# A change to a kernel

A Trainium2 kernel in raw Bass. Each change is traced through the code before it is run; then its result is given, and at the end why.

## The inputs

From the reference program:

~~~python
D_MODEL = 1024
BATCH = 1
SEQ = 256
DEPTH = 1
CHUNK = 64
Q_BLOCK = 128
EPS = 1e-6
DIFF_HEADS = 8
DIFF_DH = 64
DIFF_W = DIFF_HEADS * 2 * DIFF_DH
CH_HEADS = 8
CH_DH = 64
CH_W = CH_HEADS * CH_DH
CH_LEFT = 8
REL_CLIP = 128
PEER_HEADS = 8
PEER_NKEYS = 128
PEER_NEXP = PEER_NKEYS * PEER_NKEYS
PEER_DKEY = 128
PEER_TOPK = 16
PEER_BLOCK = 128
IN_SIZES = (DIFF_W, DIFF_W, DIFF_W, CH_W, CH_W, CH_W, D_MODEL, D_MODEL)
IN_COLS = sum(IN_SIZES)
IN_SPLITS = tuple(int(s) for s in np.cumsum(IN_SIZES)[:-1])
D_MIX = D_MODEL
D_LRU = D_MIX // 2
LRU_BLOCKS = 8
LRU_BLOCK = D_LRU // LRU_BLOCKS
CONV_WIDTH = 4
LRU_C = 8.0
N_HEADS = 8
N_KV_HEADS = 2
GQA_GROUP = N_HEADS // N_KV_HEADS
HEAD_DIM = (D_MIX - D_LRU) // N_HEADS
D_ATTN = N_HEADS * HEAD_DIM
WINDOW = 128
BLOCK_Q = 128
D_FF = 2816
RMS_EPS = 1e-6
D_IN = 2 * D_LRU + (N_HEADS + 2 * N_KV_HEADS) * HEAD_DIM
MASK_VALUE = -1e30
_drawn_inputs = setup_inputs
def setup_inputs(seed=0):
    out = dict(first_inputs(seed))
    for name, value in second_inputs(seed + 1).items():
        if name != "x":
            out[name + "_2"] = value
    return out
def setup_inputs(seed=0):
    import zlib
    import numpy as np
    out = dict(_drawn_inputs(seed))
    spreads = {}
    factors = {'b_gate': 8.0,
     'diff_lk1': 2.829,
     'diff_lq2': 2.92,
     'diff_subln_w': 4.194,
     'chunk_rel_bias': 5.658,
     'norm2_w': 8.0,
     'peer_wq': 2.976,
     'peer_keys': 2.977,
     'peer_u': 3.327,
     'peer_v': 2.956,
     'conv_b_2': 3.366,
     'b_rg_2': 42.749,
     'b_ig_2': 22.072,
     'sinks_2': 2.871,
     'ffn2_post_g_2': 3.737}
    for name, (base, spread) in spreads.items():
        noise = np.random.default_rng([zlib.crc32(name.encode()), seed]).standard_normal(out[name].shape)
        drawn = base * np.exp(spread * noise) if base else spread * noise
        out[name] = __import__('jax').numpy.asarray(drawn.astype(out[name].dtype))
    for name, factor in factors.items():
        out[name] = (out[name] * factor).astype(out[name].dtype)
    return out
~~~

## The kernel

This version passes the check below. Parts that the changes do not touch are left out, as marked.

~~~python
import numpy as np
import concourse.bass as bass
import concourse.mybir as mybir
from contextlib import ExitStack
F32 = mybir.dt.float32
F32R = mybir.dt.float32r
BF16 = mybir.dt.bfloat16
I32 = mybir.dt.int32
U32 = mybir.dt.uint32
ALU = mybir.AluOpType
ACT = mybir.ActivationFunctionType
AX = mybir.AxisListType
P = 128
T = 256
TT = T // P
D = 1024
KD = D // P
# ... lines 18 to 20 left out
PEER_H, NKEY, TOPK = 8, 128, 16
D_FF = 2816
FT = D_FF // P
LT = 4
CONV = 4
MASKED = -1e30
LAM_INIT = 0.8 - 0.6
CW = 2048
RAW = 2
RING = 4
AHEAD = RING - 1
# ... lines 32 to 34 left out
CH = {}
NCH = 0
for _name, _n in _sizes:
    CH[_name] = NCH
# ... lines 39 to 42 left out
UN = {}
_n0 = 0
for _name, _n in _usizes:
    UN[_name] = _n0
# ... lines 47 to 53 left out
SPREAD_U = 24
# ... lines 55 to 62 stand in the diff
        def sem(name):
            return ctx.enter_context(nc.semaphore(name))
        def sb(name, shape, dt=F32, at=ctx):
            return at.enter_context(nc.sbuf_tensor(name, shape, dt))
        raw = sb("raw", [P, RAW, CW])
        wh = sb("wh", [P, RING, CW], F32R)
        wl = sb("wl", [P, RING, CW], F32R)
# ... lines 70 to 76 stand in the diff
        nd = sb("nd", [P, T], at=st)
# ... lines 78 to 84 left out
        ssq = sb("ssq", [P, TT])
# ... lines 86 to 89 left out
        rstd = sb("rstd", [P, TT])
        st = ExitStack()
        y = sb("y", [P, TT, D], at=st)
        junk = sb("junk", [P, D], at=st)
        st1 = ExitStack()
        gate = sb("gate", [P, 16, T], at=st1)
# ... lines 96 to 100 left out
        bgate = sb("bgate", [P, 16], at=st1)
# ... lines 102 to 111 left out
        qkT = sb("qkT", [P, 24, T], at=st2)
# ... lines 113 to 123 left out
        st1 = ExitStack()
# ... lines 125 to 145 left out
        st1 = ExitStack()
# ... lines 147 to 152 left out
        st1 = ExitStack()
# ... lines 154 to 159 left out
        y_again = sb("y_again", [P, TT, D], at=st)
        junk_again = sb("junk_again", [P, D], at=st)
        st1 = ExitStack()
        fh = sb("fh", [P, FT, T], F32R, at=st1)
# ... lines 164 to 169 stand in the diff
        gl = sb("gl", [P, LT, T], at=st1)
        q2T = sb("q2T", [P, 5, T], at=st1)
        v2 = sb("v2", [P, TT, P], at=st1)
# ... lines 173 to 177 left out
        hs = sb("hs", [P, LT, T], at=st1)
# ... lines 179 to 185 stand in the diff
        wv = sb("wv", [P, T], at=st1)
# ... lines 187 to 200 left out
        hidden = nc.dram_tensor("hidden", (NKEY // 2, P, 2 * T), F32, kind="Internal").ap()
        gates = nc.dram_tensor("gates", (NKEY // 2, P, 2 * T), F32, kind="Internal").ap()
# ... lines 203 to 226 stand in the diff
        rb_ok = sem("rb_ok")
# ... lines 228 to 265 left out
        pool_c = sem("pool_c")
        hd_g = sem("hd_g")
        hd_m = sem("hd_m")
        a_h = sem("a_h")
# ... lines 270 to 275 stand in the diff
        ls_z = sem("ls_z")
# ... lines 277 to 287 left out
        block = ctx.enter_context(nc.Block())
# ... lines 289 to 295 stand in the diff
                sp.wait_ge(w_low, c - RAW + 1)
                sp.dma_start(raw[:, slot, :],
                             stream[bass.ds(c, 1)].rearrange("a p n -> p (a n)")).then_inc(raw_in[slot], 16)
# ... lines 299 to 304 left out
            for tt in range(TT):
                sp.wait_ge(r_ok, LAST_R + tt + 1)
                sp.dma_start(out[tt * P:tt * P + P, :], resid[:, tt, :]).then_inc(x_out, 16)
            sp.wait_ge(x_out, 32)
# ... lines 309 to 329 stand in the diff
            pool.dma_start(bgate[:, :], A["b_gate"]).then_inc(par1, 16)
            pool.dma_start(rb[:, :, :], A["rel"]).then_inc(rb_in, 16)
            pool.wait_ge(rb_in, 16)
# ... lines 333 to 339 stand in the diff
                    pool.wait_ge(at_b, 2 * h - 2)
# ... lines 341 to 343 left out
            pool.dma_start(keysT[:, :, :], A["keys"]).then_inc(keys_in, 16)
# ... lines 345 to 400 left out
            with pool.Fori(1, 15) as i:
                for j in range(4):
# ... lines 403 to 413 stand in the diff
            pool.dma_start(sinkb[:, :, :], A["sinks"].to_broadcast([P, 8])
                           .rearrange("p (a b) -> p a b", a=4)).then_inc(par2, 16)
            pool.wait_ge(pool_c, 2 + 2)
            for g, name in enumerate(("w_rg", "w_ig")):
                for r in range(2):
                    pool.dma_start(bd[SUB * r:SUB * r + SUB, g, :, SUB * r:SUB * r + SUB],
                                   A[name][r]).then_inc(par2, 16)
            pool.affine_select(out=m2[:, :], in_=m2[:, :], compare_op=ALU.is_ge, fill=MASKED,
                               base=P, pattern=[[-1, T]], channel_multiplier=1).then_inc(pool_c, 1)
# ... lines 423 to 429 stand in the diff
            def split(c, slot):
                act.wait_ge(raw_in[slot % RAW], arrived(c, slot))
                if not isinstance(c, int) or c >= RING:
                    act.wait_ge(c_done, c - RING + 1)
                act.copy(wh[:, slot, :], raw[:, slot % RAW, :]).then_inc(w_high, 1)
# ... lines 435 to 437 left out
            def ahead(c):
                if isinstance(c, int) and c + AHEAD < NCH:
                    split(c + AHEAD, (c + AHEAD) % RING)
            def ahead_at(c, cmod):
                split(c + AHEAD, (cmod + AHEAD) % RING)
            nt = [0]
            def transposed(dh, dl, tiles, to=0, bank=acc):
                for g in range(tiles // 2):
                    act.wait_ge(t_ps, nt[0] + 1)
                    act.copy(dh[:, to + 2 * g:to + 2 * g + 2, :],
                             bank[:, g, :].rearrange("p (a b) -> p a b", a=2)).then_inc(t_high, 1)
                    nt[0] += 1
            def read_acc(dst, stage, banks=4):
# ... lines 451 to 499 stand in the diff
# ... lines 500 to 505 left out
            def attention(count, n0, sb_, pb_, pt_, mx_, r_, rr_, blocks_of, out_of, sink=False, beside=None):
# ... lines 507 to 542 left out
                output(count - 2)
# ... lines 544 to 569 stand in the diff
                act.copy(pqT[:, 2 * u:2 * u + 2, :],
                         ub[:, (UN["wq"] + u) % 2, :].rearrange("p (a b) -> p a b", a=2)).then_inc(u_free, 1)
# ... lines 572 to 625 left out
            with act.Fori(0, 15) as i:
                for j in range(4):
# ... lines 628 to 645 stand in the diff
                    for j in range(2, 6):
                        hidden(i * 4 + (C + j), C + j, i * 4 + (U + j), U + j, i * 4 + (nf + j), j % 2)
# ... lines 648 to 679 stand in the diff
                src = (ub, mb)[t // 2][:, t % 2, :]
# ... lines 681 to 694 left out
            transposed(xh, xl, 4, to=4, bank=ub)
# ... lines 696 to 703 stand in the diff
            def link(ins):
                steps[0] += 1
                ins.then_inc(dve, 1)
                v.wait_ge(dve, steps[0])
            def low(c, slot):
                v.wait_ge(w_high, c + 1)
                v.tensor_tensor(wl[:, slot, :], raw[:, slot % RAW, :], wh[:, slot, :].bitcast(F32),
                                ALU.subtract).then_inc(w_low, 1)
            def ahead(c):
                if c + AHEAD < NCH:
                    low(c + AHEAD, (c + AHEAD) % RING)
            def ahead_at(c, cmod):
                low(c + AHEAD, (cmod + AHEAD) % RING)
# ... lines 717 to 724 left out
            def rms(src, dst, scratch, factor=1.0, width=D):
# ... lines 726 to 731 left out
                if factor != 1.0:
# ... lines 733 to 742 stand in the diff
                v.wait_ge(wb_used, n + 1)
            nt = [0]
# ... lines 745 to 782 stand in the diff
                    next_resid(v.scalar_tensor_tensor(resid[:, tt, :], scratch[:, tt, :], rstd[:, tt:tt + 1],
                                                      resid[:, tt, :], ALU.mult, ALU.add))
                v.wait_ge(r_ok, nr[0])
            def transposed(dh, dl, tiles, to=0, bank=acc):
                for g in range(tiles // 2):
                    v.wait_ge(t_high, nt[0] + 1)
                    v.tensor_tensor(dl[:, to + 2 * g:to + 2 * g + 2, :],
                                    bank[:, g, :].rearrange("p (a b) -> p a b", a=2),
# ... lines 791 to 801 stand in the diff
            v.wait_ge(par1, 48)
            for k in range(2):
# ... lines 804 to 814 stand in the diff
            link(v.tensor_tensor(lams[:, 4:5], lams[:, 3:4], lams[:, 2:3], ALU.subtract))
# ... lines 816 to 843 left out
            def heads_norm(n):
# ... lines 845 to 857 left out
                elif n in (21, 22):
# ... lines 859 to 863 left out
                    ins.then_inc(t_in, 1)
            first_bias(0)
            for n in range(24):
                if n + 1 < 24:
# ... lines 868 to 881 stand in the diff
                n = UN["bd"] + u
                v.wait_ge(c_done, CH["bd"] + u + 1)
                v.tensor_tensor(mg[:, 2 * u:2 * u + 2, :], ub[:, n % 2, :].rearrange("p (a b) -> p a b", a=2),
                                gate[:, 2 * u:2 * u + 2, :], ALU.mult).then_inc(u_free, 1)
# ... lines 886 to 903 left out
            def add_acc(stage):
                v.wait_ge(c_done, CH[stage] + dict(_sizes)[stage])
                for tt in range(TT):
# ... lines 907 to 914 stand in the diff
# ... lines 915 to 1020 left out
# ... lines 1021 to 1060 stand in the diff
                    lamc = cols[:, 7, :]
# ... lines 1062 to 1079 left out
            def convolve(t):
# ... lines 1081 to 1083 left out
                for w in range(1, CONV):
                    ins = v.scalar_tensor_tensor(xc[:, t, :], xin[:, t, w:w + T], cols[:, w, t:t + 1],
                                                 xc[:, t, :], ALU.mult, ALU.add)
# ... lines 1087 to 1094 stand in the diff
                    convolve(u - 3)
# ... lines 1096 to 1102 left out
            def win_weights(n):
# ... lines 1104 to 1106 left out
                if n >= 4:
# ... lines 1108 to 1114 stand in the diff
                v.wait_ge(rg_sb, t + 1)
                ins = v.tensor_scalar(la[:, t, :], gr[:, t, :], lsg[:, 3, t:t + 1], None, ALU.mult)
            ins.then_inc(la_ok, 1)
            def lru_beside(n):
# ... lines 1119 to 1126 left out
                elif n == 4:
                    v.wait_ge(mu_ok, 1)
                    link(v.tensor_tensor(gi[:, :, :], gi[:, :, :], th[:, :, :], ALU.mult))
                    for t in range(2):
                        ins = v.tensor_tensor_scan(hs[:, t, :], la[:, t, :], gi[:, t, :], 0.0, ALU.mult, ALU.add)
                elif n == 5:
# ... lines 1133 to 1139 stand in the diff
            for n in range(8):
# ... lines 1141 to 1159 left out
            transposed(xh, xl, 4, to=4, bank=ub)
# ... lines 1161 to 1172 stand in the diff
                pe.wait_ge(t_in, nin[0])
                if nt[0]:
                    pe.wait_ge(t_low, nt[0])
                for g in range(tiles // 2):
                    for k in range(2):
                        for tt in range(TT):
                            col = (2 * g + k) * P
                            last = pe.transpose(bank[:, g, k * T + tt * P:k * T + tt * P + P],
                                                src[:, tt, col:col + P], ident[:, :])
                    last.then_inc(t_ps, 1)
                    nt[0] += 1
            def three(dst, stand, move, first, last):
                (sh, sl), (mh, ml) = stand, move
                pe.matmul(dst, sh, mh, start=first, stop=False)
                pe.matmul(dst, sh, ml, start=False, stop=False)
# ... lines 1188 to 1195 stand in the diff
                                 (sh[:, k, :], sl[:, k, :]), k == 0, k == kt - 1)
# ... lines 1197 to 1203 left out
            def unit_chunk(c, cmod, u, umod, tiles=2, fresh=False):
                pe.wait_ge(w_low, c + 1)
                unit(cmod % RING, u, umod % 2, tiles=tiles, fresh=fresh).then_inc(c_done, 1)
            def acc_chunk(c, cmod, sh, sl, k0, first, last, width=2):
                pe.wait_ge(w_low, c + 1)
                slot = cmod % RING
                for k in range(4 // width):
                    for tt in range(TT):
                        for nb in range(width):
                            o = (k * width + nb) * 512
                            tok = slice(tt * P, tt * P + P)
                            ins = three(acc[:, tt * width + nb, :],
                                        (sh[:, k0 + k, tok], sl[:, k0 + k, tok]),
# ... lines 1217 to 1225 stand in the diff
                acc_chunk(CH["vd"] + k, CH["vd"] + k, xh, xl, 2 * k, k == 0, k == 3)
# ... lines 1227 to 1299 left out
            for c in range(CH["bc"], CH["bc"] + 2):
# ... lines 1301 to 1304 left out
                last.then_inc(c_done, 1)
# ... lines 1306 to 1312 stand in the diff
            pe.wait_ge(keys_in, 16)
# ... lines 1314 to 1369 left out
            with pe.Fori(1, 15) as i:
                for j in range(4):
# ... lines 1372 to 1392 stand in the diff
            for tt in range(TT):
# ... lines 1394 to 1421 left out
            transpose(o2[:, :, :, :].rearrange("p a b c -> p a (b c)"), 4, bank=ub)
# ... lines 1423 to 1429 stand in the diff
# ... lines 1430 to 1442 left out
        "qk": chunks(tiles(np.concatenate([qd, kd, qc, kc], axis=1))),
        "vd": wide(vd), "vc": wide(vc), "gate": chunks(tiles(gates)),
        "bd": chunks(tiles(n["w_branch_diff"][0])), "bc": chunks(tiles(n["w_branch_chunk"][0])),
# ... lines 1446 to 1452 left out
        gu = tiles(n[f"{b}_w_gu_2"][0]).reshape(2, FT, P, D).transpose(1, 2, 0, 3).reshape(FT, P, CW)
# ... lines 1454 to 1468 left out
    A = {
# ... lines 1470 to 1477 left out
        "w_rg": n["w_rg_2"][0].reshape(LT, 2, SUB, SUB).transpose(1, 2, 0, 3),
# ... lines 1479 to 1484 stand in the diff
    return {k: np.ascontiguousarray(a) for k, a in A.items()}
# ... lines 1486 to 1490 left out
    A = {k: nc.dram_tensor(f"in_{k}", a.shape, mybir.dt.from_np(a.dtype), kind="ExternalInput").ap()
         for k, a in arrays.items()}
# ... lines 1493 to 1496 left out
~~~

## The check

Each version is built for the chip and then run in the instruction-level simulator with its race detector on. The run must end, and the outputs must be finite and agree with the reference within bounds. A version can fail by a data race, a semaphore race, a deadlock, NaN or inf, wrong values, a read of memory that it has not written, or a refusal by the build. The simulator fills memory that was never written with NaN and refuses most reads of bytes that still belong to an earlier tile.

## Change 1, to the kernel above

~~~diff
--- before.py
+++ after.py
@@ -55,8 +55,8 @@
 BODY = 12
 def groups_at(j):
     return range(4 * (j // 3) + j % 3, 4 * (j // 3) + j % 3 + (2 if j % 3 == 2 else 1))
-NORMS = ["norm1_w", "norm2_w", "final_norm_w", "ffn1_pre_g_2", "ffn1_post_g_2", "mix_pre_g_2",
-         "g_attn", "mix_post_g_2", "ffn2_pre_g_2", "ffn2_post_g_2"]
+NORMS = ["final_norm_w", "ffn1_post_g_2", "g_attn", "mix_post_g_2", "ffn2_post_g_2"]
+PRE = ["norm1_w", "norm2_w", "ffn1_pre_g_2", "mix_pre_g_2", "ffn2_pre_g_2"]
 def build_program(nc, A, out):
     ctx = ExitStack()
     with ctx:
@@ -70,7 +70,11 @@
         resid = sb("resid", [P, TT, D])
         xh = sb("xh", [P, KD, T], F32R)
         xl = sb("xl", [P, KD, T], F32R)
-        wb = sb("wb", [P, 2, D])
+        wb = sb("wb", [P, D])
+        wcol = sb("wcol", [P, len(PRE), KD])
+        rt = sb("rt", [P, T])
+        dg = sb("dg", [P, TT, P])
+        ones = sb("ones", [P, P])
         ident = sb("ident", [P, P])
         iota = sb("iota", [P, NKEY])
         st = ExitStack()
@@ -164,6 +168,7 @@
         fl = sb("fl", [P, FT, T], F32R, at=st1)
         fs = sb("fs", [P, 2, T], at=st1)
         ff = sb("ff", [P, 2, T], at=st1)
+        fg = sb("fg", [P, 2, 2, T], at=st1)
         st1.close()
         st1 = ExitStack()
         xin = sb("xin", [P, LT, CONV - 1 + T], at=st1)
@@ -179,7 +184,6 @@
         bd = sb("bd", [P, 2, LT, P], at=st1)
         cols = sb("cols", [P, 9, LT], at=st1)
         lsg = sb("lsg", [P, 6, LT], at=st1)
-        ones = sb("ones", [P, P], at=st1)
         m2 = sb("m2", [P, T], at=st1)
         sinkb = sb("sinkb", [P, 4, 2], at=st1)
         o2 = sb("o2", [P, TT, 4, P], at=st1)
@@ -203,24 +207,34 @@
         acc = ctx.enter_context(nc.psum_tensor("acc", [P, 4, 512], F32))
         ub = ctx.enter_context(nc.psum_tensor("ub", [P, 2, 512], F32))
         mb = ctx.enter_context(nc.psum_tensor("mb", [P, 2, 512], F32))
+        def turned(k, u):
+            return (acc[:, k, 0:T] if k < 4 else mb[:, k - 4, 0:T] if k < 6 else
+                    ub[:, 1 - u % 2, (k - 6) * T:(k - 5) * T])
         raw_in = [sem(f"raw_in{k}") for k in range(RAW)]
         w_high = sem("w_high")
         w_low = sem("w_low")
         c_done = sem("c_done")
         u_free = sem("u_free")
         c_read = sem("c_read")
+        n_ps = sem("n_ps")
+        n_high = sem("n_high")
+        n_low = sem("n_low")
+        dg_ok = sem("dg_ok")
+        sc_ps = sem("sc_ps")
+        col_in = sem("col_in")
+        g_bias = sem("g_bias")
+        gl_ok = sem("gl_ok")
         t_in = sem("t_in")
         t_ps = sem("t_ps")
         t_high = sem("t_high")
         t_low = sem("t_low")
-        wb_in = [sem(f"wb_in{k}") for k in range(2)]
+        wb_in = sem("wb_in")
         wb_used = sem("wb_used")
-        x_in = sem("x_in")
+        x_in = [sem(f"x_in{k}") for k in range(TT)]
         x_out = sem("x_out")
         r_ok = sem("r_ok")
         sq_ok = sem("sq_ok")
         half_ok = sem("half_ok")
-        rs_ok = sem("rs_ok")
         consts = sem("consts")
         par1 = sem("par1")
         rb_in = sem("rb_in")
@@ -270,6 +284,7 @@
         a_l = sem("a_l")
         f_s = sem("f_s")
         f_f = sem("f_f")
+        f_h = sem("f_h")
         f_l = sem("f_l")
         v2_sb = sem("v2_sb")
         x2_sb = sem("x2_sb")
@@ -289,7 +304,8 @@
         @block.sync
         def _(sp):
             stream = A["wstream"]
-            sp.dma_start(resid[:, :, :], A["x"].rearrange("(a p) d -> p a d", p=P)).then_inc(x_in, 16)
+            for tt in range(TT):
+                sp.dma_start(resid[:, tt, :], A["x"][tt * P:tt * P + P, :]).then_inc(x_in[tt], 16)
             for c in range(RAW):
                 sp.dma_start(raw[:, c, :], stream[c]).then_inc(raw_in[c % RAW], 16)
             def load(c, slot):
@@ -309,21 +325,21 @@
         @block.gpsimd
         def _(pool):
             def load_wb(n):
-                if n >= 2:
-                    pool.wait_ge(wb_used, n - 1)
+                if n >= 1:
+                    pool.wait_ge(wb_used, n)
                 a = A[NORMS[n]]
                 w = a.shape[1]
-                pool.dma_start(wb[:, n % 2, 0:w], a.to_broadcast([P, w])).then_inc(wb_in[n % 2], 16)
-            load_wb(0)
-            load_wb(1)
+                pool.dma_start(wb[:, 0:w], a.to_broadcast([P, w])).then_inc(wb_in, 16)
+            pool.dma_start(wcol[:, :, :], A["wcols"]).then_inc(col_in, 16)
             pool.memset(ident[:, :], 0.0).then_inc(pool_c, 1)
+            pool.memset(ones[:, :], 1.0).then_inc(consts, 1)
+            pool.wait_ge(pool_c, 1)
+            pool.affine_select(out=ident[:, :], in_=ident[:, :], compare_op=ALU.not_equal, fill=1.0,
+                               base=0, pattern=[[-1, P]], channel_multiplier=1).then_inc(consts, 1)
             pool.iota(iota[:, :], [[1, NKEY]], base=0, channel_multiplier=0,
                       allow_small_or_imprecise_dtypes=True).then_inc(consts, 1)
             pool.iota(ndi[:, :], [[1, T]], base=-P, channel_multiplier=-1,
                       allow_small_or_imprecise_dtypes=True).then_inc(consts, 1)
-            pool.wait_ge(pool_c, 1)
-            pool.affine_select(out=ident[:, :], in_=ident[:, :], compare_op=ALU.not_equal, fill=1.0,
-                               base=0, pattern=[[-1, P]], channel_multiplier=1).then_inc(consts, 1)
             pool.dma_start(lq[:, :, :], A["lq"].to_broadcast([P, 4 * SUB])
                            .rearrange("p (a b) -> p a b", a=4)).then_inc(par1, 16)
             pool.dma_start(subw[:, :], A["subln"].to_broadcast([P, P])).then_inc(par1, 16)
@@ -333,7 +349,7 @@
             pool.tensor_scalar(rb[:, :, :], rb[:, :, :], 8.0, None, ALU.mult).then_inc(pool_c, 1)
             pool.wait_ge(pool_c, 2)
             pool.memset(rb[0:SUB, :, T - SUB:T], MASKED).then_inc(rb_ok, 1)
-            load_wb(2)
+            load_wb(0)
             pool.wait_ge(nd_ok, 1)
             for h in range(HEADS):
                 if h >= 2:
@@ -403,11 +419,9 @@
                     value_step(i, j)
             for j in range(4):
                 value_step(15, j)
-            for n in range(3, 6):
-                load_wb(n)
+            load_wb(1)
             pool.wait_ge(par2_go, 1)
             pool.memset(xin[:, :, 0:CONV - 1], 0.0).then_inc(x2_sb, 1)
-            pool.memset(ones[:, :], 1.0).then_inc(x2_sb, 1)
             pool.memset(bd[:, :, :, :], 0.0).then_inc(pool_c, 1)
             pool.memset(m2[:, :], 0.0).then_inc(pool_c, 1)
             pool.dma_start(cols[:, :, :], A["cols"]).then_inc(par2, 16)
@@ -423,7 +437,7 @@
             pool.wait_ge(pool_c, 2 + 3)
             pool.affine_select(out=m2[:, :], in_=m2[:, :], compare_op=ALU.is_gt, fill=MASKED,
                                base=0, pattern=[[1, T]], channel_multiplier=-1).then_inc(x2_sb, 1)
-            for n in range(6, len(NORMS)):
+            for n in range(2, len(NORMS)):
                 load_wb(n)
         @block.scalar
         def _(act):
@@ -451,49 +465,49 @@
                 act.wait_ge(c_done, CH[stage] + dict(_sizes)[stage])
                 for b in range(banks):
                     tt, nb = (b // 2, b % 2) if banks == 4 else (b, 0)
-                    last = act.copy(dst[:, tt, nb * 512:nb * 512 + 512], acc[:, b, :])
+                    last = act.activation(dst[:, tt, nb * 512:nb * 512 + 512], acc[:, b, :], ACT.Copy,
+                                          scale=rstd[:, tt:tt + 1])
                 last.then_inc(c_read, 1)
-            nsq, nr, nrs = [0], [0], [0]
+            nsq, nr, nn = [0], [0], [0]
             halves = [0]
-            def squares(src_of, scratch, ready=True, nh=None):
-                for tt in range(TT):
-                    if ready:
-                        nr[0] += 1
-                        act.wait_ge(r_ok, nr[0])
-                    if not ready and tt == 1 and nh is not None:
-                        nh[0] += 1
-                        act.wait_ge(half_ok, nh[0])
-                    if nsq[0]:
-                        act.wait_ge(sq_ok, nsq[0])
-                    act.activation(scratch[:, :], src_of(tt), ACT.Square, accum_out=ssq[:, tt:tt + 1]
-                                   ).then_inc(sq_ok, 1)
-                    nsq[0] += 1
+            def square(src, scratch, tt):
+                if nsq[0]:
+                    act.wait_ge(sq_ok, nsq[0])
+                act.activation(scratch[:, :], src, ACT.Square, accum_out=ssq[:, tt:tt + 1]).then_inc(sq_ok, 1)
+                nsq[0] += 1
+            def square_resid(scratch, tt):
+                nr[0] += 1
+                act.wait_ge(r_ok, nr[0])
+                square(resid_of(tt), scratch, tt)
+            def square_acc(scratch):
+                square(acc_of(0), scratch, 0)
+                halves[0] += 1
+                act.wait_ge(half_ok, halves[0])
+                square(acc_of(1), scratch, 1)
+            def normed(w, u):
+                for k in range(KD):
+                    act.wait_ge(n_ps, nn[0] + (KD if k >= 6 else k + 1))
+                    act.activation(xh[:, k, :], turned(k, u), ACT.Copy,
+                                   scale=wcol[:, w, k:k + 1]).then_inc(n_high, 1)
+                nn[0] += KD
             def resid_of(tt):
                 return resid[:, tt, :]
             def acc_of(tt):
                 return acc[:, 2 * tt:2 * tt + 2, :].rearrange("p a b -> p (a b)")
-            def scaled(dst):
-                nrs[0] += 1
-                act.wait_ge(rs_ok, nrs[0])
-                act.activation(dst[:, 1, :], dst[:, 1, :], ACT.Copy, scale=rstd[:, 1:2]).then_inc(t_in, 1)
-            act.wait_ge(x_in, 16)
-            squares(resid_of, junk, ready=False)
-            for c in range(AHEAD - 1):
+            act.wait_ge(x_in[0], 16)
+            square(resid_of(0), junk, 0)
+            act.wait_ge(col_in, 16)
+            normed(0, UN["qk"])
+            split(0, 0)
+            act.wait_ge(x_in[1], 16)
+            square(resid_of(1), junk, 1)
+            for c in range(1, AHEAD):
                 split(c, c)
-            scaled(y)
-            transposed(xh, xl, KD)
-            split(AHEAD - 1, AHEAD - 1)
             for j in range(4):
                 ahead(j)
-                act.wait_ge(c_done, j + 1)
-                act.copy(qkT[:, 2 * j:2 * j + 2, :],
-                         ub[:, j % 2, :].rearrange("p (a b) -> p a b", a=2)).then_inc(u_free, 1)
             with act.Fori(1, 3) as i:
                 for j in range(4):
                     ahead_at(i * 4 + j, j)
-                    act.wait_ge(c_done, i * 4 + (j + 1))
-                    act.copy(qkT[:, bass.ds(i * 8 + 2 * j, 2), :],
-                             ub[:, j % 2, :].rearrange("p (a b) -> p a b", a=2)).then_inc(u_free, 1)
             for c in range(CH["vd"], CH["vd"] + 4):
                 ahead(c)
             read_acc(vd, "vd")
@@ -544,26 +558,28 @@
                 turn(count - 1)
                 output(count - 1)
             def gates_beside(n):
+                if n % 3 == 0 and n:
+                    gate_bias(n // 3 - 1)
                 if n % 3 == 2:
-                    g = n // 3
-                    ahead(CH["gate"] + g)
-                    act.wait_ge(c_done, CH["gate"] + g + 1)
-                    for k in range(2):
-                        last = act.activation(gate[:, 2 * g + k, :], ub[:, 0, k * T:k * T + T],
-                                              ACT.Identity, bias=bgate[:, 2 * g + k:2 * g + k + 1])
-                    last.then_inc(u_free, 1)
+                    ahead(CH["gate"] + n // 3)
+            def gate_bias(g):
+                act.wait_ge(u_free, 2 + UN["gate"] + g + 1)
+                for k in range(2):
+                    act.activation(gate[:, 2 * g + k, :], gate[:, 2 * g + k, :], ACT.Identity,
+                                   bias=bgate[:, 2 * g + k:2 * g + k + 1]).then_inc(g_bias, 1)
             attention(24, 0, s_sb, p_sb, pT, smx, rs, rr, lambda n: (1 if n < 16 else 2) * (1 + n % 2),
                       lambda n: (1, y[:, n % 2, n // 2 * P:n // 2 * P + P]) if n < 16 else
                       (2, oc[:, n % 2, (n - 16) // 2, :]), beside=gates_beside)
-            act.wait_ge(u_free, 2 + UN["bd"])
+            gate_bias(7)
+            act.wait_ge(g_bias, 16)
             act.activation(gate[:, :, :], gate[:, :, :], ACT.Sigmoid).then_inc(gate_ok, 1)
             transposed(odh, odl, KD)
             transposed(och, ocl, 4)
             for c in range(CH["bd"], CH["bd"] + 6 + 4):
                 ahead(c)
-            squares(resid_of, junk)
-            scaled(y)
-            transposed(xh, xl, KD)
+            for tt in range(TT):
+                square_resid(junk, tt)
+            normed(1, UN["wq"])
             for u in range(4):
                 ahead(CH["wq"] + u)
                 act.wait_ge(c_done, CH["wq"] + u + 1)
@@ -628,18 +644,19 @@
                     value_step(i, j)
             for j in range(4):
                 value_step(15, j)
-            squares(resid_of, junk_again)
-            def ffn(gu, dn, nf):
-                squares(resid_of, junk_again)
-                scaled(y_again)
-                transposed(xh, xl, KD)
+            for tt in range(TT):
+                square_resid(junk_again, tt)
+            def ffn(gu, dn, nf, w):
+                square_resid(junk_again, 0)
+                normed(w, UN[gu])
+                square_resid(junk_again, 1)
                 C, U = CH[gu], UN[gu]
                 def hidden(c, cmod, u, umod, n, b):
                     ahead_at(c, cmod)
-                    act.wait_ge(c_done, c + 1)
                     if not isinstance(n, int) or n >= 2:
                         act.wait_ge(f_f, n - 1)
-                    act.activation(fs[:, b, :], ub[:, umod % 2, 0:T], ACT.Silu).then_inc(f_s, 1)
+                    act.wait_ge(u_free, u + 3)
+                    act.activation(fs[:, b, :], fg[:, b, 0, :], ACT.Silu).then_inc(f_s, 1)
                 for j in range(2):
                     hidden(C + j, C + j, U + j, U + j, nf + j, j % 2)
                 with act.Fori(0, 5) as i:
@@ -648,32 +665,27 @@
                 for c in range(CH[dn], CH[dn] + 11):
                     ahead(c)
                 act.wait_ge(c_done, CH[dn] + 11)
-                squares(acc_of, junk_again, ready=False, nh=halves)
-            ffn("gu1", "dn1", 0)
-            squares(resid_of, junk_again)
-            scaled(y_again)
-            transposed(xh, xl, KD)
-            act.wait_ge(x2_sb, 3)
+                square_acc(junk_again)
+            ffn("gu1", "dn1", 0, 2)
+            square_resid(junk_again, 0)
+            normed(3, UN["in2"])
+            square_resid(junk_again, 1)
             for u in range(7):
                 ahead(CH["in2"] + u)
-                act.wait_ge(c_done, CH["in2"] + u + 1)
-                b = (UN["in2"] + u) % 2
-                src = ub[:, b, :].rearrange("p (a b) -> p a b", a=2)
-                if u < 2:
-                    act.copy(xin[:, 2 * u:2 * u + 2, CONV - 1:], src).then_inc(u_free, 1)
-                elif u < 4:
-                    act.activation(gl[:, 2 * u - 4:2 * u - 2, :], src, ACT.Gelu_apprx_tanh).then_inc(u_free, 1)
-                elif u < 6:
-                    act.copy(q2T[:, 2 * u - 8:2 * u - 6, :], src).then_inc(u_free, 1)
-                else:
-                    act.copy(q2T[:, 4, :], src[:, 0, :]).then_inc(u_free, 1)
+                if 2 <= u < 4:
+                    act.wait_ge(u_free, 2 + UN["in2"] + u + 1)
+                    act.activation(gl[:, 2 * u - 4:2 * u - 2, :], gl[:, 2 * u - 4:2 * u - 2, :],
+                                   ACT.Gelu_apprx_tanh).then_inc(gl_ok, 1)
                 if u == 2:
                     act.wait_ge(ls_z, 1)
                     act.activation(lsg[:, 1, :], lsg[:, 0, :], ACT.Exp).then_inc(ls_e, 1)
                 if u == 4:
                     act.wait_ge(ls_z, 2)
                     act.activation(lsg[:, 3, :], lsg[:, 2, :], ACT.Ln).then_inc(ls_e, 1)
-            act.copy(v2[:, :, :], mb[:, :, 0:P]).then_inc(v2_sb, 1)
+            act.wait_ge(c_done, CH["in2"] + 7)
+            for tt in range(TT):
+                last = act.activation(v2[:, tt, :], mb[:, tt, 0:P], ACT.Copy, scale=rstd[:, tt:tt + 1])
+            last.then_inc(v2_sb, 1)
             act.wait_ge(par2, 96)
             for t in range(LT):
                 act.wait_ge(rg_ps, t + 1)
@@ -696,8 +708,8 @@
             for c in range(CH["wo"] + 1, CH["wo"] + 4):
                 ahead(c)
             act.wait_ge(c_done, CH["wo"] + 4)
-            squares(acc_of, junk_again, ready=False, nh=halves)
-            ffn("gu2", "dn2", 22)
+            square_acc(junk_again)
+            ffn("gu2", "dn2", 22, 4)
         @block.vector
         def _(v):
             steps = [0]
@@ -733,10 +745,10 @@
                     link(v.tensor_scalar(rstd[:, :], rstd[:, :], factor, None, ALU.mult))
                 n = nwb[0]
                 nwb[0] += 1
-                v.wait_ge(wb_in[n % 2], 16 * (n // 2 + 1))
+                v.wait_ge(wb_in, 16 * (n + 1))
                 for tt in range(TT):
                     last = v.scalar_tensor_tensor(dst[:, tt, :], src[:, tt, :], rstd[:, tt:tt + 1],
-                                                  wb[:, n % 2, 0:width], ALU.mult, ALU.mult)
+                                                  wb[:, 0:width], ALU.mult, ALU.mult)
                     if tt == 0:
                         link(last)
                 last.then_inc(wb_used, 1)
@@ -745,38 +757,52 @@
             def go_transpose():
                 v.engine_nop().then_inc(t_in, 2)
             nsq = [0]
-            def weighted(src_of, dst, banks=False):
-                n = nwb[0]
-                nwb[0] += 1
-                v.wait_ge(wb_in[n % 2], 16 * (n // 2 + 1))
-                if banks:
-                    v.tensor_tensor(dst[:, 1, :], src_of(1), wb[:, n % 2, :], ALU.mult).then_inc(half_ok, 1)
-                    v.wait_ge(sq_ok, nsq[0] + 1)
-                    last = v.tensor_tensor(dst[:, 0, :], src_of(0), wb[:, n % 2, :], ALU.mult)
-                else:
-                    for tt in range(TT):
-                        last = v.tensor_tensor(dst[:, tt, :], src_of(tt), wb[:, n % 2, :], ALU.mult)
-                last.then_inc(wb_used, 1)
+            def rstd_ready():
                 nsq[0] += 2
                 v.wait_ge(sq_ok, nsq[0])
                 link(v.tensor_scalar(var[:, :], ssq[:, :], 1.0 / D, EPS, ALU.mult, ALU.add))
                 rsqrt(rstd[:, :], var[:, :], nw_i[:, :], nw_a[:, :], nw_b[:, :])
+            def weighted(dst):
+                n = nwb[0]
+                nwb[0] += 1
+                v.wait_ge(wb_in, 16 * (n + 1))
+                v.tensor_tensor(dst[:, 1, :], acc_of(1), wb[:, :], ALU.mult).then_inc(half_ok, 1)
+                v.wait_ge(sq_ok, nsq[0] + 1)
+                v.tensor_tensor(dst[:, 0, :], acc_of(0), wb[:, :], ALU.mult).then_inc(wb_used, 1)
+                rstd_ready()
                 v.wait_ge(wb_used, n + 1)
             def resid_of(tt):
                 return resid[:, tt, :]
             def acc_of(tt):
                 return acc[:, 2 * tt:2 * tt + 2, :].rearrange("p a b -> p (a b)")
-            def norm(dst):
-                weighted(resid_of, dst)
-                v.engine_nop().then_inc(rs_ok, 1)
-                v.tensor_scalar(dst[:, 0, :], dst[:, 0, :], rstd[:, 0:1], None, ALU.mult).then_inc(t_in, 1)
+            nn = [0]
+            def normed(w, u):
+                for k in range(KD):
+                    v.wait_ge(n_high, nn[0] + (KD if k >= 6 else k + 1))
+                    v.scalar_tensor_tensor(xl[:, k, :], turned(k, u),
+                                           wcol[:, w, k:k + 1], xh[:, k, :].bitcast(F32),
+                                           ALU.mult, ALU.subtract).then_inc(n_low, 1)
+                nn[0] += KD
+            nsc = [0]
+            def diagonal():
+                rstd_ready()
+                for tt in range(TT):
+                    last = v.tensor_scalar(dg[:, tt, :], ident[:, :], rstd[:, tt:tt + 1], None, ALU.mult)
+                last.then_inc(dg_ok, 1)
+            def scale_row():
+                nsc[0] += 1
+                v.wait_ge(sc_ps, nsc[0])
+                link(v.tensor_copy(rt[:, :], mb[:, 0, 0:T]))
+            def scaled(dst, bank):
+                return v.tensor_tensor(dst, ub[:, bank, :].rearrange("p (a b) -> p a b", a=2),
+                                       rt[:, None, :].to_broadcast([P, 2, T]), ALU.mult)
             nr = [0]
             def next_resid(ins):
                 nr[0] += 1
                 ins.then_inc(r_ok, 1)
             def add_norm(stage, scratch, factor=1.0):
                 v.wait_ge(c_done, CH[stage] + dict(_sizes)[stage])
-                weighted(acc_of, scratch, banks=True)
+                weighted(scratch)
                 if factor != 1.0:
                     link(v.tensor_scalar(rstd[:, :], rstd[:, :], factor, None, ALU.mult))
                 for tt in range(TT):
@@ -791,11 +817,13 @@
                                     dh[:, to + 2 * g:to + 2 * g + 2, :].bitcast(F32),
                                     ALU.subtract).then_inc(t_low, 1)
                     nt[0] += 1
-            v.wait_ge(x_in, 16)
-            norm(y)
-            for c in range(AHEAD - 1):
-                low(c, c)
-            v.wait_ge(consts, 3)
+            v.wait_ge(col_in, 16)
+            normed(0, UN["qk"])
+            low(0, 0)
+            v.wait_ge(consts, 2)
+            diagonal()
+            low(1, 1)
+            v.wait_ge(consts, 4)
             link(v.scalar_tensor_tensor(nd[:, :], ndi[:, :], -1.0, ndi[:, :], ALU.mult, ALU.min))
             link(v.tensor_scalar(nd[:, :], nd[:, :], 8.0, None, ALU.mult))
             v.memset(nd[0:SUB, T - SUB:T], MASKED).then_inc(nd_ok, 1)
@@ -804,11 +832,17 @@
                 link(v.tensor_tensor_reduce(lqj[:, :], lq[:, 2 * k, :], lq[:, 2 * k + 1, :], 1.0, 0.0,
                                             ALU.mult, ALU.add, lams[:, k:k + 1]))
             v.engine_nop().then_inc(lam_s, 2)
-            transposed(xh, xl, KD)
             low(AHEAD - 1, AHEAD - 1)
-            with v.Fori(0, 3) as i:
+            def project(i, j):
+                ahead_at(i * 4 + j, j)
+                v.wait_ge(c_done, i * 4 + (j + 1))
+                scaled(qkT[:, bass.ds(i * 8 + 2 * j, 2), :], j % 2).then_inc(u_free, 1)
+            scale_row()
+            for j in range(4):
+                project(0, j)
+            with v.Fori(1, 3) as i:
                 for j in range(4):
-                    ahead_at(i * 4 + j, j)
+                    project(i, j)
             for c in range(CH["vd"], CH["gate"]):
                 ahead(c)
             v.wait_ge(lam_e, 1)
@@ -868,14 +902,17 @@
                     first_bias(n + 1)
                 first_weights(n)
                 if n % 3 == 2:
-                    ahead(CH["gate"] + n // 3)
+                    g = n // 3
+                    ahead(CH["gate"] + g)
+                    v.wait_ge(c_done, CH["gate"] + g + 1)
+                    scaled(gate[:, 2 * g:2 * g + 2, :], 0).then_inc(u_free, 1)
                 heads_norm(n)
             v.wait_ge(at_d, 24)
             go_transpose()
             transposed(odh, odl, KD)
             transposed(och, ocl, 4)
             mg = y[:, :, :].rearrange("p a (b c) -> p (a b) c", c=T)
-            v.wait_ge(t_low, 4 + 4 + 2)
+            v.wait_ge(t_low, 4 + 2)
             v.wait_ge(gate_ok, 1)
             for u in range(4):
                 ahead(CH["bd"] + u)
@@ -907,8 +944,10 @@
                     next_resid(v.tensor_tensor(resid[:, tt, :], resid[:, tt, :], acc_of(tt), ALU.add))
                 v.wait_ge(r_ok, nr[0])
             add_acc("out")
-            norm(y)
-            transposed(xh, xl, KD)
+            rstd_ready()
+            for tt in range(TT):
+                v.tensor_scalar(y[:, tt, :], resid[:, tt, :], rstd[:, tt:tt + 1], None, ALU.mult).then_inc(t_in, 1)
+            normed(1, UN["wq"])
             for u in range(4):
                 ahead(CH["wq"] + u)
             lowest = -3.0e38
@@ -1021,40 +1060,50 @@
             for j in range(4):
                 value_step(15, j)
             add_acc("pv")
-            weighted(resid_of, y_again)
+            rstd_ready()
+            n = nwb[0]
+            nwb[0] += 1
+            v.wait_ge(wb_in, 16 * (n + 1))
             for tt in range(TT):
-                next_resid(v.tensor_scalar(resid[:, tt, :], y_again[:, tt, :], rstd[:, tt:tt + 1], None,
-                                           ALU.mult))
+                ins = v.scalar_tensor_tensor(resid[:, tt, :], resid[:, tt, :], rstd[:, tt:tt + 1], wb[:, :],
+                                             ALU.mult, ALU.mult)
+                next_resid(ins)
+            v.engine_nop().then_inc(wb_used, 1)
             v.wait_ge(r_ok, nr[0])
-            def ffn(gu, dn, nf):
-                norm(y_again)
-                transposed(xh, xl, KD)
+            def ffn(gu, dn, nf, w):
+                normed(w, UN[gu])
+                diagonal()
                 C, U = CH[gu], UN[gu]
-                def hidden(c, cmod, umod, n, b, dst):
+                def hidden(c, cmod, u, umod, n, b, dst):
                     ahead_at(c, cmod)
+                    if isinstance(n, int) and n == nf:
+                        scale_row()
+                    v.wait_ge(c_done, c + 1)
+                    scaled(fg[:, b, :, :], umod % 2).then_inc(u_free, 1)
+                    v.wait_ge(u_free, u + 3)
                     v.wait_ge(f_s, n + 1)
                     if not isinstance(n, int) or n >= 2:
                         v.wait_ge(f_l, n - 1)
-                    v.tensor_tensor(ff[:, b, :], fs[:, b, :], ub[:, umod % 2, T:2 * T], ALU.mult
+                    v.tensor_tensor(ff[:, b, :], fs[:, b, :], fg[:, b, 1, :], ALU.mult
                                     ).then_inc(f_f, 1)
                     v.wait_ge(f_f, n + 1)
-                    v.tensor_copy(fh[:, dst, :], ff[:, b:b + 1, :]).then_inc(u_free, 1)
-                    v.wait_ge(u_free, 2 + U - nf + n + 1)
+                    v.tensor_copy(fh[:, dst, :], ff[:, b:b + 1, :]).then_inc(f_h, 1)
+                    v.wait_ge(f_h, n + 1)
                     v.tensor_tensor(fl[:, dst, :], ff[:, b:b + 1, :], fh[:, dst, :].bitcast(F32),
                                     ALU.subtract).then_inc(f_l, 1)
                 for j in range(2):
-                    hidden(C + j, C + j, U + j, nf + j, j % 2, slice(j, j + 1))
+                    hidden(C + j, C + j, U + j, U + j, nf + j, j % 2, slice(j, j + 1))
                 with v.Fori(0, 5) as i:
                     for j in range(2, 6):
-                        hidden(i * 4 + (C + j), C + j, U + j, i * 4 + (nf + j), j % 2,
+                        hidden(i * 4 + (C + j), C + j, i * 4 + (U + j), U + j, i * 4 + (nf + j), j % 2,
                                bass.ds(i * 4 + j, 1))
                 for c in range(CH[dn], CH[dn] + 11):
                     ahead(c)
                 add_norm(dn, y_again, factor=0.5)
-            ffn("gu1", "dn1", 0)
+            ffn("gu1", "dn1", 0, 2)
             v.engine_nop().then_inc(par2_go, 1)
-            norm(y_again)
-            transposed(xh, xl, KD)
+            normed(3, UN["in2"])
+            diagonal()
             def softplus(part):
                 if part == 0:
                     v.wait_ge(par2, 96)
@@ -1087,8 +1136,23 @@
                     if w < CONV - 1:
                         link(ins)
                 ins.then_inc(xc_ok, 1)
+            def take(u):
+                b = (UN["in2"] + u) % 2
+                v.wait_ge(c_done, CH["in2"] + u + 1)
+                if u < 2:
+                    ins = scaled(xin[:, 2 * u:2 * u + 2, CONV - 1:], b)
+                elif u < 4:
+                    ins = scaled(gl[:, 2 * u - 4:2 * u - 2, :], b)
+                elif u < 6:
+                    ins = scaled(q2T[:, 2 * u - 8:2 * u - 6, :], b)
+                else:
+                    ins = v.tensor_tensor(q2T[:, 4, :], ub[:, b, 0:T], rt[:, :], ALU.mult)
+                ins.then_inc(u_free, 1)
             for u in range(7):
                 ahead(CH["in2"] + u)
+                if u == 0:
+                    scale_row()
+                take(u)
                 if u == 1:
                     softplus(0)
                 if u >= 3:
@@ -1108,7 +1172,7 @@
                     v.wait_ge(at_d, 24 + n - 3)
                 link(v.tensor_tensor(rs2[:, b, :], rs2[:, b, :], es2[:, b, :], ALU.add))
                 v.reciprocal(rr2[:, n % 4, :], rs2[:, b, :]).then_inc(at_a, 1)
-            v.wait_ge(x2_sb, 3)
+            v.wait_ge(x2_sb, 2)
             link(v.tensor_scalar(nsink[:, :, :], sinkb[:, :, :], -1.0, None, ALU.mult))
             win_bias(0)
             for t in range(LT):
@@ -1133,7 +1197,7 @@
                     for t in range(2, 4):
                         ins = v.tensor_tensor_scan(hs[:, t, :], la[:, t, :], gi[:, t, :], 0.0, ALU.mult, ALU.add)
                     link(ins)
-                    v.wait_ge(u_free, 2 + UN["in2"] + 4)
+                    v.wait_ge(gl_ok, 2)
                     link(v.tensor_tensor(hs[:, :, :], hs[:, :, :], gl[:, :, :], ALU.mult))
                 elif n == 6:
                     v.tensor_tensor(gr[:, :, :], hs[:, :, :], hs[:, :, :], ALU.mult).then_inc(yq_ok, 1)
@@ -1161,12 +1225,31 @@
             for c in range(CH["wo"] + 1, CH["wo"] + 4):
                 ahead(c)
             add_norm("wo", y_again)
-            ffn("gu2", "dn2", 22)
+            ffn("gu2", "dn2", 22, 4)
         @block.tensor
         def _(pe):
             pe.sem_inc(u_free, 2)
-            pe.wait_ge(consts, 3)
+            pe.wait_ge(consts, 2)
             nt = [0]
+            nn = [0]
+            nr = [0]
+            nsc = [0]
+            def turn_normed(src, u, ready):
+                for tt in range(TT):
+                    pe.wait_ge(*ready[tt])
+                    for k in range(KD):
+                        last = pe.transpose(turned(k, u)[:, tt * P:tt * P + P],
+                                            src[:, tt, k * P:k * P + P], ident[:, :])
+                        if tt == TT - 1:
+                            last.then_inc(n_ps, 1)
+                nn[0] += KD
+            def turn_resid(count, u):
+                turn_normed(resid, u, [(r_ok, count + tt + 1) for tt in range(TT)])
+            def scale_row():
+                nsc[0] += 1
+                pe.wait_ge(dg_ok, nsc[0])
+                pe.matmul(mb[:, 0, 0:T], ones[:, :], dg[:, :, :].rearrange("p a b -> p (a b)"),
+                          start=True, stop=True).then_inc(sc_ps, 1)
             nin = [0]
             def transpose(src, tiles, bank=acc):
                 nin[0] += 2
@@ -1188,8 +1271,8 @@
                 return pe.matmul(dst, sl, mh, start=False, stop=last)
             def unit_tile(slot, ubank, t, kt=KD, at=0, sh=xh, sl=xl, fresh=False):
                 for k in range(kt):
-                    if fresh and t == 0 and k % 2 == 0:
-                        pe.wait_ge(t_low, nt[0] - (kt - k) // 2 + 1)
+                    if fresh and t == 0:
+                        pe.wait_ge(n_low, nn[0] - KD + k + 1)
                     o = at + (t * kt + k) * P
                     last = three(ub[:, ubank, t * T:t * T + T],
                                  (wh[:, slot, o:o + P], wl[:, slot, o:o + P]),
@@ -1217,9 +1300,12 @@
                                         (wh[:, slot, o:o + 512], wl[:, slot, o:o + 512]),
                                         first and k == 0, last and k == 4 // width - 1)
                 ins.then_inc(c_done, 1)
-            transpose(y, KD)
-            pe.wait_ge(t_low, nt[0])
-            with pe.Fori(0, 3) as i:
+            turn_normed(resid, UN["qk"], [(x_in[tt], 16) for tt in range(TT)])
+            for j in range(4):
+                unit_chunk(j, j, j, j, fresh=j == 0)
+                if j == 0:
+                    scale_row()
+            with pe.Fori(1, 3) as i:
                 for j in range(4):
                     unit_chunk(i * 4 + j, j, i * 4 + j, j)
             for k in range(4):
@@ -1306,7 +1392,8 @@
             pe.wait_ge(bt_done, 4)
             for k in range(4):
                 acc_chunk(CH["out"] + k, CH["out"] + k, xh, xl, 2 * k, k == 0, k == 3)
-            transpose(y, KD)
+            nin[0] += 2
+            turn_normed(y, UN["wq"], [(t_in, nin[0] - 1 + tt) for tt in range(TT)])
             for u in range(4):
                 unit_chunk(CH["wq"] + u, CH["wq"] + u, UN["wq"] + u, UN["wq"] + u, fresh=u == 0)
             pe.wait_ge(u_free, 2 + UN["wq"] + 4)
@@ -1372,21 +1459,25 @@
                     value_step(i, j)
             for j in range(4):
                 value_step(15, j, last=j == 3)
-            def ffn(gu, dn, nf):
-                transpose(y_again, KD)
+            def ffn(gu, dn, nf, count):
+                turn_resid(count, UN[gu])
                 C, U = CH[gu], UN[gu]
                 for j in range(2):
                     unit_chunk(C + j, C + j, U + j, U + j, fresh=j == 0)
+                    if j == 0:
+                        scale_row()
                 with pe.Fori(0, 5) as i:
                     for j in range(2, 6):
                         unit_chunk(i * 4 + (C + j), C + j, i * 4 + (U + j), U + j)
                 pe.wait_ge(f_l, nf + FT)
                 for k in range(11):
                     acc_chunk(CH[dn] + k, CH[dn] + k, fh, fl, 2 * k, k == 0, k == 10)
-            ffn("gu1", "dn1", 0)
-            transpose(y_again, KD)
+            ffn("gu1", "dn1", 0, 4)
+            turn_resid(6, UN["in2"])
             for u in range(6):
                 unit_chunk(CH["in2"] + u, CH["in2"] + u, UN["in2"] + u, UN["in2"] + u, fresh=u == 0)
+                if u == 0:
+                    scale_row()
             c = CH["in2"] + 6
             pe.wait_ge(w_low, c + 1)
             unit(c % RING, UN["in2"] + 6, (UN["in2"] + 6) % 2, tiles=1)
@@ -1423,7 +1514,7 @@
             pe.wait_ge(t_low, nt[0])
             for k in range(2, 4):
                 acc_chunk(CH["wo"] + k, CH["wo"] + k, xh, xl, 2 * k, False, k == 3)
-            ffn("gu2", "dn2", FT)
+            ffn("gu2", "dn2", FT, 8)
 def layout(inputs):
     n = {k: np.asarray(a) for k, a in inputs.items()}
     def tiles(w):
@@ -1479,6 +1570,7 @@
         "w_ig": n["w_ig_2"][0].reshape(LT, 2, SUB, SUB).transpose(1, 2, 0, 3),
         "g_attn": by_pair(n["g_attn_out_2"], 1),
     }
+    A["wcols"] = np.stack([n[name].reshape(KD, P).T for name in PRE], axis=1)
     for name in NORMS:
         if name not in A:
             A[name] = n[name].reshape(1, D)
~~~

### Trace

1. Hunks in order.
 - NORMS shrinks to five rows; PRE lists five.
 - SBUF: `wb` halves; `wcol`, `rt`, `dg`, global `ones` and `fg` appear.
 - `turned(k,u)` maps tile k to acc 0-3, mb 0-1, or a half of `ub[1-u%2]`.
 - Semaphores: n_ps, n_high, n_low, dg_ok, sc_ps, col_in, g_bias, gl_ok, f_h; wb_in becomes single, x_in double; rs_ok goes.
 - Sync: x in two DMAs. Pool: consts order, wb loads, x2_sb 3 to 2.
 - ACT: `square`, `normed`, `gate_bias`, rstd scale in `read_acc` and v2; PSUM copies leave.
 - DVE: `normed`, `diagonal`, `scale_row`, `scaled`, `project`, `take`, ffn through `fg`.
 - PE: `turn_normed`, `scale_row`, `fresh` on n_low. Layout: `wcols`.

2. Space. Global: -4096+160+1024+1024+512 = -1376 bytes. The ffn scope gains 4096, net +2720, on about 104 KiB of visible permanent tiles, 12 KiB of y/junk copies and about 49 KiB of fh/fl/fs/ff; well below 208 KiB. Closed.

3. Algebra. xh+xl now hold w·x transposed, without rstd. `dg` = ident·rstd per tile; `ones`ᵀ@`dg` puts token t's rstd in every row of `rt`. Features-by-token outputs (qkT, gate, fg, xin, gl, q2T) are multiplied by `rt`. Token-by-feature outputs (vd, vc, v2) use `rstd[:, tt:tt+1]`. For wq, y is multiplied by rstd before transposing, so the plain `pqT` copy is right. The gate bias comes after the scaling. `wcols` is [128,5,8], entry (p,w,k) = weight k·128+p, matching a transposed tile's partition p. PRE indices 0,1,2,3,4 match the callers.

4. Could the bank sharing collide? `turn_normed` increments n_ps only on tt=1, in k order. For k<6 each tile has its own bank; ACT waits k+1. Tiles 6 and 7 share a ub bank, so ACT waits all 8 and DVE waits n_high 8 before reading 6. The Trainium skill makes same-bank access by two engines an error; these waits exclude it. Unit u writes `ub[u%2]`, the other bank. Unit u+1 follows the fresh unit, which waited n_low nn-8+k+1 up to all eight. `mb[:,0]` is rewritten by `scale_row` after that same unit. Closed by `pe.wait_ge(n_low, nn[0] - KD + k + 1)`.

5. Start-up. PE waits consts 2: Pool increments in order, ones then ident, then two iotas; DVE waits 2 for ident and 4 for the iotas. DVE: `normed`, `low(0,0)`, `diagonal` (sq_ok 2). ACT: square 0, normed, split 0, square 1. PE: unit 0 needs w_low 1 and n_low 8, then dg_ok 1. No cycle. `split(4)` needs c_done 1, from unit 0. project(0,0) needs w_high 4, and split(3) needs no c_done. The pipeline moves.

6. r_ok counts: out 1-2, pv 3-4, final norm 5-6, dn1 7-8, wo 9-10, dn2 11-12. PE uses counts 4, 6, 8, so it waits 5/6, 7/8, 9/10. ACT's own counter gives the same numbers. sq_ok: nine pairs on ACT (qk, wq, final, gu1, dn1, in2, wo, gu2, dn2), nine `rstd_ready` calls on DVE. Closed.

7. t_in and t_low. The qk transpose no longer uses them. od and oc take nin 2 and 4; wq then waits 5 and 6, which DVE's two `y` writes provide. `v.wait_ge(t_low, 4 + 2)` equals KD/2 + 2. The bd call on PE is left out, so whether it used `fresh` cannot be seen; the old fresh formula would not fit nt after a second transpose of 2, which speaks against it.

8. ffn. Trip n: `scaled` needs c_done c+1 and raises u_free to 2+u+1; ACT waits u+3, the same number. Reuse of `fg[b]` at n+2: ACT's read is closed by f_s n+1, DVE's by f_f n+1. f_h n+1 replaces the old u_free wait; in the second ffn nf=22, f_h already 22, so 23 is right. Middle trip i=2, j=3: n=11, b=1, bank (U+3)%2 on both engines. Last n=21. `dg` is rewritten only after DVE waited sc_ps. mb is not reused until later units whose u_free follows `take(0)`, after the rt copy; unit 2 of in2 needs take(0).

9. wb. Use order: final 0, ffn1_post 1, g_attn 2, mix_post 3, ffn2_post 4, equal to NORMS. Load n waits wb_used n. For the final norm the increment rides on `v.engine_nop()` after two unlinked reads. Does it finish before them? The Trainium skill says an ENGINE_NOP reaches the engine and VectorE's queue is strict FIFO, but it also warns that consecutive instructions overlap. It does not state its completion outright. `load_wb(1)` then needs a Pool wake and a DMA, with about a microsecond of first-byte delay. Small remaining risk.

10. Gates. `gate_bias(g)` waits 2+UN+g+1, met by DVE's `scaled` at n=3g+2; ACT asks at n=3g+3. DVE needs step n=3g+2 weights and the bias of 3g+3 first. The body of `attention` is left out, so the exact place of `beside` is unseen; one step of slack is given. g 0..6 come at n=3..21, gate_bias(7) after; g_bias reaches 16 before the sigmoid.

11. xin padding. ACT's x2_sb wait is gone, and DVE waits x2_sb 2 only after the convolve loop. Are columns 0:3 read unordered? softplus(0) runs at u==1 and waits par2 96, that is all six DMAs. The bd DMAs are issued after `pool.wait_ge(pool_c, 2 + 2)`, met by the bd and m2 memsets, which follow the xin memset. The skill says each Pool core starts N+1 after its share of N, and completion joins all cores, so m2 done implies xin done. convolve(0) is at u=3. Closed by par2.

12. gl: ACT waits u_free for take(2), take(3); DVE reads after gl_ok 2. v2: c_done in2+7 follows dg_ok, so rstd is ready. Operands: `scaled` reads one PSUM and one SBUF input, legal; `rt[:, None, :].to_broadcast` is a zero-step middle dim. Its acceptance by the builder rests on unseen code.

13. Weighing. No certain fault was found. The riskiest access is the convolve's read of the xin pad, ordered by par2 96 through pool_c 4. Left over are the engine_nop on wb_used, the unseen attention order and the broadcast view. The forecast is a pass.

Verdict before the run: it passes the check (chance of passing: 76 in 100).

### Result

The version passed the check. It also gave the right result on a Trainium2 chip.

## Why change 1 passed

A near version failed with a data race:

~~~text
PsumBankConflict: PSUM bank conflict (core 0): Activation READ(acc) and the earlier PE WRITE(acc) both use PSUM bank 0, partitions 0-31, and nothing orders them: the earlier instruction is PE instruction #10 and engine Activation is only synchronized with PE instructions through #9.
Prior Instruction I-4167 :  PE Matmult out=[dt.float32@acc_set+384:[[2048, 128], [1, 128]]] in=[dt.float32@ident_set:[[128, 128], [1, 128]], dt.float32@resid_set+1152:[[2048, 128], [1, 128]]] start_tensor_calc=True stop_tensor_calc=True is_transpose=True tile_size=(128, 128) tile_position=(0, 0)  update:S[n_ps]++1
[cut]
~~~

From that version to this one (the hunks that bear on the fault; 12 others are left out):

~~~diff
--- before.py
+++ after.py
@@ -208,4 +208,7 @@
         ub = ctx.enter_context(nc.psum_tensor("ub", [P, 2, 512], F32))
         mb = ctx.enter_context(nc.psum_tensor("mb", [P, 2, 512], F32))
+        def turned(k, u):
+            return (acc[:, k, 0:T] if k < 4 else mb[:, k - 4, 0:T] if k < 6 else
+                    ub[:, 1 - u % 2, (k - 6) * T:(k - 5) * T])
         raw_in = [sem(f"raw_in{k}") for k in range(RAW)]
         w_high = sem("w_high")
@@ -482,8 +485,8 @@
                 act.wait_ge(half_ok, halves[0])
                 square(acc_of(1), scratch, 1)
-            def normed(w):
+            def normed(w, u):
                 for k in range(KD):
-                    act.wait_ge(n_ps, nn[0] + k + 1)
-                    act.activation(xh[:, k, :], acc[:, k // 2, k % 2 * T:k % 2 * T + T], ACT.Copy,
+                    act.wait_ge(n_ps, nn[0] + (KD if k >= 6 else k + 1))
+                    act.activation(xh[:, k, :], turned(k, u), ACT.Copy,
                                    scale=wcol[:, w, k:k + 1]).then_inc(n_high, 1)
                 nn[0] += KD
@@ -774,8 +777,8 @@
                 return acc[:, 2 * tt:2 * tt + 2, :].rearrange("p a b -> p (a b)")
             nn = [0]
-            def normed(w):
+            def normed(w, u):
                 for k in range(KD):
-                    v.wait_ge(n_high, nn[0] + k + 1)
-                    v.scalar_tensor_tensor(xl[:, k, :], acc[:, k // 2, k % 2 * T:k % 2 * T + T],
+                    v.wait_ge(n_high, nn[0] + (KD if k >= 6 else k + 1))
+                    v.scalar_tensor_tensor(xl[:, k, :], turned(k, u),
                                            wcol[:, w, k:k + 1], xh[:, k, :].bitcast(F32),
                                            ALU.mult, ALU.subtract).then_inc(n_low, 1)
@@ -910,5 +913,5 @@
             transposed(och, ocl, 4)
             mg = y[:, :, :].rearrange("p a (b c) -> p (a b) c", c=T)
-            v.wait_ge(t_low, 4 + 4 + 2)
+            v.wait_ge(t_low, 4 + 2)
             v.wait_ge(gate_ok, 1)
             for u in range(4):
@@ -1232,15 +1235,15 @@
             nr = [0]
             nsc = [0]
-            def turn_normed(src, ready):
+            def turn_normed(src, u, ready):
                 for tt in range(TT):
                     pe.wait_ge(*ready[tt])
                     for k in range(KD):
-                        last = pe.transpose(acc[:, k // 2, k % 2 * T + tt * P:k % 2 * T + tt * P + P],
+                        last = pe.transpose(turned(k, u)[:, tt * P:tt * P + P],
                                             src[:, tt, k * P:k * P + P], ident[:, :])
                         if tt == TT - 1:
                             last.then_inc(n_ps, 1)
                 nn[0] += KD
-            def turn_resid(count):
-                turn_normed(resid, [(r_ok, count + tt + 1) for tt in range(TT)])
+            def turn_resid(count, u):
+                turn_normed(resid, u, [(r_ok, count + tt + 1) for tt in range(TT)])
             def scale_row():
                 nsc[0] += 1
~~~

The easiest place to break is the overlap of PE's transposes with ACT's and DVE's reads of the turned tiles. PE makes a first pass over eight tiles, then a second that increments `n_ps` per tile; ACT starts on tile 0 while PE still writes later tiles. The Trainium skill supplies the rule: two engines may not access one PSUM bank and quadrant at once, even at different columns.

The near version put tiles 0 and 1 in `acc` bank 0 through `acc[:, k // 2, ...]`, and ACT waited only for `n_ps` 1. The message names the pair's later write: `acc_set+384` is tile 1, token half 1 (256+128), read from `resid_set+1152`. It is PE #10, after eight first-pass transposes and #9; ACT was synchronized only through #9.

`turned(k, u)` gives tiles 0 to 5 a bank each. Tiles 6 and 7 share `ub[:, 1 - u % 2, ...]`, so `(KD if k >= 6 else k + 1)` makes ACT wait for all eight transposes and DVE for all eight ACT reads. The fresh unit writes the other `ub` bank, and its `n_low` waits free the shared bank before the next unit.

The near version also kept `v.wait_ge(t_low, 4 + 4 + 2)`; with the qk increments gone only 4 + 2 arrive by then, so a hang would likely have followed (not run).

The trace in hindsight. The forecast was right, and step 4 decided it: separate banks, the full waits for tiles 6 and 7, and the `n_low` waits of the fresh unit. Step 7's "KD/2 + 2" is also the right count, 6.

Step 2 is false in "about 49 KiB of fh/fl/fs/ff": the four hold 22+22+2+2 = 48 KiB. Its "about 104 KiB of visible permanent tiles" is also short: 104 KiB is raw, wh, wl, resid, xh and xl alone, and the old wb (8 KiB), ident and iota bring the printed ones to about 113 KiB before the change. The conclusion stands.

The pass settles, for the checker, step 9's doubt on `v.engine_nop().then_inc(wb_used, 1)` and step 12's on the broadcast view; the right result on the chip does not by itself prove the nop's ordering. Steps 7 and 10 rested partly on left-out lines (the bd call, the body of `attention`). Step 13 ranked the xin pad riskiest; the near run shows that the bank sharing was where it broke.

To carry over. When PE fills PSUM tiles while another engine already reads earlier ones, check that each semaphore step releases a whole bank, not just a tile; for tiles sharing a bank and quadrant the reader has to wait for the last write into it, unless PE's later write there waits for that reader, and counts on a shared semaphore must shrink when a producer leaves and no other takes over its increments.
